# A change to a kernel

A Trainium2 kernel in raw Bass. Each change is traced through the code before it is run; then its result is given, and at the end why.

## The inputs

From the reference program:

~~~python
D_MODEL = 1024
BATCH = 1
SEQ = 256
DEPTH = 2
HEAD_DIM = 64
BLOCK = 128
LRU_WIDTH = D_MODEL // 2
LRU_BLOCKS = 8
LRU_BLOCK = LRU_WIDTH // LRU_BLOCKS
CONV_WIDTH = 4
LRU_C = 8.0
FOX_HEADS = (D_MODEL // 2) // HEAD_DIM
DIL_HEADS = (D_MODEL // 2) // HEAD_DIM
DIL_PATTERN = ((128, 1), (512, 4), (2048, 16))
SWA_Q_HEADS = (D_MODEL // 2) // HEAD_DIM
SWA_KV_HEADS = 2
SWA_WINDOW = 128
MEM_LEN = 256
XA_HEADS = 4
XA_HEAD_DIM = D_MODEL // XA_HEADS
D_FF = 4 * D_MODEL
ROPE_THETA = 10000.0
EPS = 1e-6
N_EVEN = (DEPTH + 1) // 2
N_ODD = DEPTH // 2
FOX_W = FOX_HEADS * HEAD_DIM
DIL_W = DIL_HEADS * HEAD_DIM
SWA_QW = SWA_Q_HEADS * HEAD_DIM
SWA_KW = SWA_KV_HEADS * HEAD_DIM
AB_IN = 2 * LRU_WIDTH + 3 * FOX_W + FOX_HEADS
AB_MIX = LRU_WIDTH + FOX_W
CD_IN = 3 * DIL_W + SWA_QW + 2 * SWA_KW
CD_MIX = DIL_W + SWA_QW
DEPTH_2 = 1
GRID_W = 64
N_Q_HEADS = 8
N_KV_HEADS = 2
ATTN_WIDTH = N_Q_HEADS * HEAD_DIM
KV_WIDTH = N_KV_HEADS * HEAD_DIM
Q_BLOCK = 128
DN_HEADS = 8
def setup_inputs(seed=0):
    out = dict(first_inputs(seed))
    for name, value in second_inputs(seed + 1).items():
        if name != "x":
            out[name + "_2"] = value
    return out
def setup_inputs(seed=0):
    import zlib
    import numpy as np
    out = dict(_drawn_inputs(seed))
    spreads = {}
    factors = {'lru_b_a': 8.0,
     'lru_b_i': 3.425,
     'cd_sink': 8.0,
     'xa_norm': 3.073,
     'b_ada_2': 5.005,
     'norm1_w_2': 3.358,
     'q_norm_w_2': 8.0,
     'k_norm_w_2': 8.0,
     'dn_norm_w_2': 7.719,
     'norm2_w_2': 3.332}
    for name, (base, spread) in spreads.items():
        noise = np.random.default_rng([zlib.crc32(name.encode()), seed]).standard_normal(out[name].shape)
        drawn = base * np.exp(spread * noise) if base else spread * noise
        out[name] = __import__('jax').numpy.asarray(drawn.astype(out[name].dtype))
    for name, factor in factors.items():
        out[name] = (out[name] * factor).astype(out[name].dtype)
    return out
~~~

## The kernel

This version passes the check below. Parts that the changes do not touch are left out, as marked.

~~~python
import itertools
import math
from contextlib import ExitStack
import numpy as np
import concourse.bass as bass
from concourse import mybir
F32 = mybir.dt.float32
ALU = mybir.AluOpType
ACT = mybir.ActivationFunctionType
AX = mybir.AxisListType
P = 128
S = 256
D = 1024
DC = D // P
# ... lines 15 to 18 left out
NE = 16
CAP = 2 * S // NE
# ... lines 21 to 25 left out
UNIT = DC * 512
NB = 32
COLS = {}
NCOL = 0
# ... lines 30 to 38 left out
NCON = 0
# ... lines 40 to 93 left out
def dense_units(a):
    ada_units = {}
    units = []
# ... lines 97 to 135 left out
def program(nc, a, out, plan):
    ctx = ExitStack()
    with ctx:
        def sb(name, n):
            return ctx.enter_context(nc.sbuf_tensor(name, [P, n], F32))
        def sem(name):
            return ctx.enter_context(nc.semaphore(name))
        ring = sb("ring", SLOTS * UNIT)
        xTt, hTt, side = sb("xT", DC * S), sb("hT", DC * S), sb("side", 2080)
        cols, cons, small_w = sb("cols", NCOL), sb("cons", NCON), sb("small_w", 64 + 256 + 128)
        arena, lru_w_, rtp = sb("arena", 13104), sb("lru_w", 1024), sb("root_pairs", 1024)
        more, rt, rs, sml = sb("more", 1280), sb("root", S), sb("rstd", S), sb("sml", 856)
        extra = sb("extra", UNIT)
        pb = ctx.enter_context(nc.psum_tensor("pb", [P, 8, 512], F32))
# ... lines 150 to 161 left out
        ident, ones, eps = con("ident"), con("ones"), con("eps")
# ... lines 163 to 166 left out
        xT, hT, memT = view(xTt, 0, DC, S), view(hTt, 0, DC, S), view(side, 0, DC, S)
# ... lines 168 to 214 left out
        hgT, yq, PGq = view(side, 512, 2, P), view(side, 1024, S), view(side, 1280, S)
# ... lines 216 to 223 left out
        csil, modc, g1s, g2s, wq8, hgt1 = small(8), small(48), small(8), small(8), small(1), small(8)
# ... lines 225 to 233 left out
        units = [(a["w_dense"][u], *size) for u, size in enumerate(plan[0])]
# ... lines 235 to 279 left out
        filled = [sem(f"bank_filled{i}") for i in range(8)]
# ... lines 281 to 283 left out
        x_in, mem_in, out_sent = sem("x_loaded"), sem("mem_loaded"), sem("out_sent")
# ... lines 285 to 319 left out
        fin_dve, fin_act = sem("result_chunks_vector"), sem("result_chunks_scalar")
        last_part = [sem(f"last_unit_part{i}_loaded") for i in range(4)]
# ... lines 322 to 330 left out
        marks = [0] * 8
# ... lines 332 to 336 left out
        for _s, _h in STAGES:
            FIRST_HEAD[_s] = sum(HEADS[s] for s in FIRST_HEAD)
        CAUSAL = {"fox": "m_fox", "dil": "m_dil", "swa": "m_swa"}
        FOX = [("fox", p) for p in range(4)]
        CD = [(stage, p) for stage in ("dil", "swa") for p in range(4)]
        WIDE = ("xa0", "xa1")
        FINISHED = (0, 1, 2, 3, 6, 7, 4, 5)
        HALF = (slice(0, 4), slice(4, 8))
# ... lines 345 to 350 stand in the diff
        SUMS_OF_UP = {1: ("s1", "s3", "s2", "s4")}
        def sum_count(layer, i, which):
            return 4 * (7 * layer + i - 1) + SUMS_OF_UP.get(i, ("s1", "s2", "s3", "s4")).index(which) + 1
        def weight_sums(layer, which, n):
            return 4 * (5 * layer + FIVE.index(which)) + n
# ... lines 356 to 367 left out
        def wide_sum(k):
            return wsum[2][:, k, :] if k < 3 else rs[:, :]
# ... lines 370 to 379 left out
        decays = ring[:, ASLOT * UNIT + 3584:ASLOT * UNIT + 4096]
# ... lines 381 to 384 left out
        def copied(eng, *names):
            for name in names:
                b, _, use = fillings[name]
                eng.wait_ge(freed[b], use)
# ... lines 389 to 398 left out
        def _(pe):
            at, bank, hs = [0], [0], [0]
            def fill(name, b=None):
                if b is None:
                    b = bank[0]
                    bank[0] = (b + 1) % 4
                if taken[b]:
                    pe.wait_ge(freed[b], taken[b])
                taken[b] += 1
                fillings[name] = (b, None, taken[b])
                return pb[:, b, :]
            def mark(ins, name, complete=True, u=None):
                b, _, use = fillings[name]
                marks[b] += 1
                ins.then_inc(filled[b], 1)
                if complete:
                    fillings[name] = (b, marks[b], use)
                if u is not None:
                    unit_read[u] = (b, marks[b])
            def take():
                while at[0] in ada_units:
                    at[0] += 1
                u = at[0]
                at[0] += 1
                if u in (NDENSE + ESLOT.index(R0), NDENSE + ESLOT.index(GSLOT)):
                    pe.wait_ge(halves_in, 32)
                if u < len(units) - 1:
                    pe.wait_ge(loaded[slot_of[u]], {SLOTS + 2: 32, SLOTS + 3: 48, SLOTS + 5: 96}.get(slot_of[u], 16) * nth[u])
                return slot_ap(u), u
            def mm(o, l, r, st, sp):
                return nc.tensor.matmul(o, l, r, start=st, stop=sp)
# ... lines 430 to 636 left out
            def grouped_attention(ready):
# ... lines 638 to 645 left out
                def turn(p):
                    for e in range(2):
# ... lines 648 to 650 left out
                        for kb in range(2):
                            for qb in range(2):
                                c = kb * S + qb * P
                                last = nc.tensor.transpose(ps[:, c:c + P], grouped(p, e)[0][:, qb, kb * P:(kb + 1) * P], ident)
# ... lines 655 to 666 left out
                for p in range(4):
# ... lines 668 to 670 left out
                    turn(p)
                    if p < 3:
                        scores(p + 1)
                    gates(n, 2, 4)
                    gates(n, 3, 4)
# ... lines 676 to 681 stand in the diff
                ps = fill(f"gu{e}", e % 2)
                for m in range(4):
                    if e == 0 and m == 1:
                        copied(pe, "xe00_second")
                    if m == 2 and between is not None:
# ... lines 687 to 692 stand in the diff
                        for q in range(4):
                            last = mm(ps[quad(q), :], xe[m // 2][:, 2 * (m % 2) + k, rows_:rows_ + CAP], w[k][:, 512 * q:512 * q + 512],
                                      m == 0 and k == 0, m == 3 and k == 1)
                    mark(last, f"gu{e}", m == 3, u)
            def turn_gates(e):
                pe.wait_ge(PG_ready, e + 1)
                ps = fill(f"pg{e}", 2)
                for t in range(TT):
                    last = nc.tensor.transpose(ps[:, t * P:(t + 1) * P], Pq[:, t * P:(t + 1) * P], ident)
                mark(last, f"pg{e}")
            def turn_hidden(e):
                pe.wait_ge(hg_ready, e + 1)
                ps = fill(f"ht{e}", 2)
                for c in range(2):
                    last = nc.tensor.transpose(ps[:, c * P:(c + 1) * P], hg[:, c * P:(c + 1) * P], ident)
                mark(last, f"ht{e}")
            def down(e):
                copied(pe, f"ht{e}")
                ps = fill(f"dn{e}", 3)
                for m in range(2):
                    w, u = take()
                    for i in range(4):
                        f = 4 * m + i
                        if u == NDENSE + ONCE:
# ... lines 717 to 724 stand in the diff
                                      f == 0, f == 7)
                    mark(last, f"dn{e}", m == 1, u)
            def combine(e):
                copied(pe, f"dn{e}", f"pg{e}")
# ... lines 729 to 748 stand in the diff
                u = at[0]
                at[0] += 1
                w = slot_ap(u)
                ps = [fill(f"ab_u{b}") for b in range(2)]
                for k in range(DC):
# ... lines 754 to 759 left out
                    for b in range(2):
                        for j in range(2):
                            last = nc.tensor.matmul(ps[b][:, j * S:(j + 1) * S], w[:, k, (2 * b + j) * P:(2 * b + j + 1) * P], raw_x[:, k, :],
                                                    start=k == 0 and j == 0, stop=k == DC - 1, skip_group_check=True)
# ... lines 764 to 768 left out
            for i in range(20):
                nc.tensor.matmul(pb[:, 3, 0:P], epsm, epsm, start=True, stop=True)
# ... lines 771 to 775 left out
            for k in range(DC):
                ready(k)
                last = mm(ps[0:8, 0:S], w_f[:, k, :], hT[:, k, :], k == 0, k == DC - 1)
            mark(last, "ab_f")
            columns("ab_gate", hT)
# ... lines 781 to 799 left out
            def cross_columns(layer, which, banks, middle=None):
# ... lines 801 to 810 left out
                for x in "1567423":
# ... lines 812 to 823 left out
                    for f in range(2):
                        for k in range(4):
# ... lines 826 to 828 left out
                            last = nc.tensor.matmul(ps[b][:, o:o + P], lhs[x][:, k, f * P:(f + 1) * P], rhs[x][:, k, :],
                                                    start=x in "156" and f == 0 and k == 0, stop=x not in "15" and k == 3,
                                                    skip_group_check=True)
# ... lines 832 to 881 left out
            def up_columns(layer, i, ready):
# ... lines 883 to 892 left out
                for x in "1567423":
# ... lines 894 to 905 left out
                    for f in range(2):
                        for k in range(4):
# ... lines 908 to 910 left out
                            last = nc.tensor.matmul(ps[b][:, o:o + P], lhs[x][:, k, f * P:(f + 1) * P], rhs[x][:, k, :],
                                                    start=x in "156" and f == 0 and k == 0, stop=x not in "15" and k == 3,
                                                    skip_group_check=True)
                    mark(last, name, True, u if x == "3" else None)
                    product_done["up", layer, i, x] = (banks[b], marks[banks[b]])
            def mlp(layer):
# ... lines 917 to 922 left out
                for i in range(8):
# ... lines 924 to 936 left out
                    for n in order:
# ... lines 938 to 944 left out
                        for k in range(4):
                            last = nc.tensor.matmul(pq[j[0]][:, FEAT[j[1]]], rows_[l](k), cols_[r](k),
                                                    start=g == 0 and k == 0 and n < 4, stop=g == 3 and k == 3,
                                                    skip_group_check=True)
# ... lines 949 to 961 left out
            def mixer_columns(which, banks, middle=None):
# ... lines 963 to 971 left out
                for x in "1567423":
# ... lines 973 to 984 left out
                    for f in range(2):
                        for k in range(4):
# ... lines 987 to 989 left out
                            last = nc.tensor.matmul(ps[b][:, o:o + P], lhs[x][:, k, f * P:(f + 1) * P], rhs[x][:, k, :],
                                                    start=x in "156" and f == 0 and k == 0, stop=x not in "15" and k == 3,
                                                    skip_group_check=True)
# ... lines 993 to 1382 left out
            for t in range(TT):
                last = nc.tensor.transpose(ps[0:NE, t * P:(t + 1) * P], aff[:, t, :], ident)
            mark(last, "affT")
            turn_row(1, 1)
            for q in range(4):
                fill(f"sum{q}", 4 + q)
# ... lines 1389 to 1391 left out
            for name, n, src in (("selM", 1, rw[3]), ("selT", 2, rw[2])):
                ps = fill(name)
                pe.wait_ge(sel_ready, n)
                for t in range(TT):
                    last = nc.tensor.transpose(ps[:, 16 * t:16 * t + 16], src[:, t * P:(t + 1) * P], ident[0:NE, 0:NE])
# ... lines 1397 to 1408 left out
                mark(last, "xe00_second" if g == i == 0 else f"xe{g}{i}")
            gather(0, 0, 3)
            for e in range(NE):
                gate_up(e, (lambda: gather(0, 1, 2)) if e == 0 else None)
                if e % EG == EG - 1 and e < NE - 1:
# ... lines 1414 to 1422 stand in the diff
            return pb[:, b, :], freed[b]
        def pairs(ps):
            return ps.rearrange("p (a b) -> p a b", a=2)
        def fours(ps):
            return ps.rearrange("p (a b) -> p a b", a=4)
        @block.sync
        def _(sp):
# ... lines 1430 to 1453 left out
            def load_quarters(places, at):
                for t, where, n in places:
                    sp.dma_start(t[:, where:where + n], units[NDENSE + TWICE][0][:, at:at + n]).then_inc(loaded[SLOTS + 5], 16)
                    at += n
            sp.dma_start(xT, a["xT"].rearrange("(c p) t -> p c t", p=P)).then_inc(x_in, 16)
            order = list(range(len(units)))
            order.insert(NDENSE + ESLOT.index(TSLOT), order.pop(NDENSE - 1))
            for u in order:
                w, nr, ncol = units[u]
                if u == 2:
                    sp.dma_start(lru_w_[:, :], a["lru_w"]).then_inc(lru_w_in, 16)
                    sp.dma_start(cons[:, EARLY:NCON], a["cons"][:, EARLY:NCON]).then_inc(late_in, 16)
# ... lines 1466 to 1472 left out
                if u == GATES_AT - 4:
                    sp.dma_start(extra[:, :], units[NDENSE][0]).then_inc(loaded[XSLOT], 16)
# ... lines 1475 to 1482 left out
                if u == NDENSE + ESLOT.index(SLOTS):
                    sp.wait_ge(dn_ready, 2)
                    load_quarters(QUARTERS[:4], 0)
                    sp.dma_start(cons[:, LAST:NCON], units[NDENSE + ESLOT.index(SLOTS + 2)][0][:, UNIT // 2:UNIT]).then_inc(loaded[SLOTS + 2], 16)
                    sp.dma_start(cons[:, DEAD:DEAD + 1024], units[NDENSE + ONCE][0][:, 0:1024]).then_inc(loaded[SLOTS + 3], 16)
                if u == NDENSE + ESLOT.index(LSLOT):
                    sp.wait_ge(mg_ready, 4)
                    sp.dma_start(half_unit(NDENSE + ESLOT.index(GSLOT), 1), units[NDENSE + ESLOT.index(GSLOT)][0][:, UNIT // 2:UNIT]).then_inc(halves_in, 16)
                if u == NDENSE + ESLOT.index(R0):
                    full(sp, "wo1_0")
                    sp.dma_start(half_unit(u, 0), w[:, 0:UNIT // 2]).then_inc(halves_in, 16)
                if before in ada_units:
                    sp.wait_ge(ada_ready, ada_units[before] + 1)
                elif before is not None:
                    b, m = unit_read[before]
                    sp.wait_ge(filled[b], m)
# ... lines 1499 to 1502 left out
                if u == NDENSE + ONCE:
                    full(sp, "h2_11")
                    load_quarters(QUARTERS[4:], sum(n for _, _, n in QUARTERS[:4]))
# ... lines 1506 to 1510 left out
                if u == NDENSE + ESLOT.index(SLOTS + 2):
                    sp.dma_start(arena[:, 8192:8192 + UNIT // 2], w[:, 0:UNIT // 2]).then_inc(loaded[SLOTS + 2], 16)
                    continue
                if u == NDENSE + ESLOT.index(R0):
                    sp.dma_start(half_unit(u, 1), w[:, UNIT // 2:UNIT]).then_inc(loaded[slot_of[u]], 16)
                    continue
                if u == NDENSE + ESLOT.index(GSLOT):
                    sp.dma_start(half_unit(u, 0), w[:, 0:UNIT // 2]).then_inc(loaded[slot_of[u]], 16)
                    continue
                if slot_of[u] == SLOTS + 2:
                    for i, half_ in enumerate(slot_ap(u)):
                        sp.dma_start(half_, w[:, i * UNIT // 2:(i + 1) * UNIT // 2]).then_inc(loaded[SLOTS + 2], 16)
# ... lines 1523 to 1525 left out
                if u == 0:
                    for i in range(4):
                        part = slice(i * UNIT // 4, (i + 1) * UNIT // 4)
                        sp.dma_start(t[:, at:at + UNIT][:, part], w[:, part]).then_inc(first_part[i] if i < 3 else loaded[slot_of[u]], 16)
                elif u < len(units) - 1:
                    sp.dma_start(t[:, at:at + n], w[:, 0:n]).then_inc(loaded[slot_of[u]], 16)
                else:
                    for i in range(4):
                        part = slice(i * UNIT // 4, (i + 1) * UNIT // 4)
                        sp.dma_start(t[:, at:at + UNIT][:, part], w[:, part]).then_inc(last_part[i], 16)
                if before in (up_unit[0, 0], up_unit[1, 0]):
                    full(sp, "norm_mlp0" if before == up_unit[0, 0] else "norm_mlp1")
# ... lines 1538 to 1548 stand in the diff
            pool.wait_ge(filled[b], done)
            pool.wait_ge(mn_ready, 9)
            for c in range(DC):
                nc.gpsimd.tensor_scalar(raw(c), memT[:, c, :], col("mem_norm1", c), None, ALU.mult).then_inc(mn_ready, 1)
            pool.wait_ge(pads, 2)
            nc.gpsimd.memset(s_R, 0.0).then_inc(one_ready, 1)
# ... lines 1555 to 1557 left out
            pool.wait_ge(filled[b], m)
# ... lines 1559 to 1587 left out
        def _(act):
            def fn(o, i, f, **kw):
                return nc.scalar.activation(o, i, f, **kw)
# ... lines 1591 to 1595 left out
            def copy(name, dst, src=lambda ps: ps, scale=1.0):
                ps, free = full(act, name)
                fn(dst, src(ps), ACT.Copy, scale=scale).then_inc(free, 1)
# ... lines 1599 to 1605 left out
            def pair_squares(tag, gain=None):
                for i in range(4):
                    copied(act, f"{tag}{i // 2}_{i % 2}")
                    if gain is not None:
                        fn(raw(2 * i + 1), xT[:, 2 * i + 1, :], ACT.Copy, scale=gain(2 * i + 1)).then_inc(raw_act, 1)
                    fn(sq[:, 2 * i:2 * i + 2, :], xT[:, 2 * i:2 * i + 2, :], ACT.Square).then_inc(norm_sq, 2)
            def root(tag):
                ps, free = full(act, f"norm_{tag}")
                fn(rt[:, :], ps[:, 0:S], ACT.Sqrt, scale=1.0 / D, bias=eps).then_inc(free, 1)
# ... lines 1615 to 1617 left out
            def shift(at):
                for c in range(DC):
                    shifted[0] += 1
                    act.wait_ge(hs_ready, shifted[0])
                    fn(hT[:, c, :], hT[:, c, :], ACT.Identity, bias=modc[:, at + c:at + c + 1]).then_inc(h_ready, 1)
# ... lines 1623 to 1625 left out
            def gates(n):
                ps, free = full(act, f"sg{n // 2}_{n % 2}")
                dst = (sga, sgd)[n // 4]
                fn(dst[:, 2 * (n % 4):2 * (n % 4) + 2, :], pairs(ps), ACT.Tanh, scale=0.5).then_inc(free, 1)
# ... lines 1630 to 1693 left out
            act.dma_start(cons[:, 0:EARLY], a["cons"][:, 0:EARLY]).then_inc(small_in, 16)
# ... lines 1695 to 1728 left out
            def mem_squares(i):
                if i in (1, 2):
                    act.wait_ge(mem_in, 16)
                    c = 4 * i - 4
                    fn(hT[:, c:c + 4, :], memT[:, c:c + 4, :], ACT.Square).then_inc(norm_sq, 4)
# ... lines 1734 to 1736 left out
            def first_block(layer, which):
                b, m = product_done["cross", layer, which, "1"]
                act.wait_ge(filled[b], m)
                fn(block_of(layer, which)[1], pairs(pb[:, b, :])[:, 0, :].rearrange("p (f t) -> p f t", f=2), ACT.Copy).then_inc(q1_copied, 1)
            def last_block(layer, which):
                b, _, use = fillings[f"x{which}{layer}_0"]
                act.wait_ge(out_ready, blocks_out_of(layer, which, 2))
                fn(block_of(layer, which)[0], pairs(pb[:, b, :])[:, 0, :].rearrange("p (f t) -> p f t", f=2), ACT.Copy).then_inc(freed[b], 1)
            def cross(layer, added):
# ... lines 1746 to 1753 left out
                for i in range(2):
                    b, m = product_done["value", layer, i, 0]
                    act.wait_ge(filled[b], m)
                    fn(vt[:, 0, 512 * i:512 * i + S], pb[:, b, 0:S], ACT.Copy).then_inc(vp_ready, 1)
# ... lines 1758 to 1761 left out
            def up_squares(layer, i):
                n = 7 * layer + i - 1
                fills = [fillings[f"up{layer}_{i}_{j}"] for j in range(3)]
                def product(x):
                    b, m = product_done["up", layer, i, x]
                    act.wait_ge(filled[b], m)
# ... lines 1768 to 1775 left out
                def square(z, f, t):
                    fn(hid[:, 4 * i + 2 * f:4 * i + 2 * f + 2, TOK[t]], pairs(z), ACT.Square).then_inc(hid_ready, 1)
                product("1")
                act.wait_ge(hid_ready, hid_count(layer, i - 1))
                fn(uz[0], pb[:, fills[0][0], FEAT[0]], ACT.Copy).then_inc(p1_copied, 1)
# ... lines 1781 to 1791 left out
            def mlp(layer):
                pair_squares(f"xo{layer}_", lambda c: col(f"mlp_norm{layer}", c))
                root(f"mlp{layer}")
                for n in range(2):
                    copied(act, f"up{layer}_0_{n}")
                    fn(hid[:, 2 * n:2 * n + 2, :], pairs(hrelu[:, n, :]), ACT.Square).then_inc(hid_ready, 1)
                for i in range(1, 8):
                    up_squares(layer, i)
                for i in range(2):
# ... lines 1801 to 1803 left out
                    act.wait_ge(filled[b], m)
                    ps = pb[:, b, :]
                    fn(quarters[0], ps[:, FEAT[0]], ACT.Copy).then_inc(q_copied, 1)
                    for c in FINISHED[4 * i:4 * i + 4]:
                        copied(act, f"dn{layer}_{c // 4}_{c % 4}")
                        if layer == 0:
                            fn(raw(c), xT[:, c, :], ACT.Copy, scale=col("cd_norm", c)).then_inc(raw_act, 1)
                            fn(sq[:, c, :], xT[:, c, :], ACT.Square).then_inc(norm_sq, 1)
                        else:
                            fn(sq[:, c, :], xT[:, c, :], ACT.Square)
                            fn(raw(c), xT[:, c, :], ACT.Square, scale=col("final_norm", c)).then_inc(norm_sq, 2)
# ... lines 1815 to 1817 left out
            def first_of_mixer(which, scale):
                b, m = product_done["mixer", which, "1"]
                act.wait_ge(filled[b], m)
                fn(mixer_block(which)[1], pb[:, b, FEAT[0]].rearrange("p (f t) -> p f t", f=2), ACT.Copy, scale=scale).then_inc(m1_copied, 1)
            def last_of_mixer(which, scale):
                b, _, use = fillings[f"cd_{which}0"]
                act.wait_ge(mout_ready, 2 * (MIXER.index(which) // 2) + 2)
                fn(mixer_block(which)[0], pb[:, b, FEAT[0]].rearrange("p (f t) -> p f t", f=2), ACT.Copy, scale=scale).then_inc(freed[b], 1)
            def swap_halves(r):
                for p in range(0, P, 32):
                    other = p + 32 if p % 64 == 0 else p - 32
                    fn(ROTATED[r][p:p + 32], zr[other:other + 32, 2 * r:2 * r + 2, :], ACT.Copy).then_inc(swapped, 1)
# ... lines 1830 to 1838 left out
            act.wait_ge(filled[b], m)
            fn(vt[:, 0, FEAT[0]], pb[:, b, FEAT[0]], ACT.Copy).then_inc(mv_copied, 1)
# ... lines 1841 to 1851 left out
            fn(rt[:, :], ps[:, 0:S], ACT.Sqrt, scale=1.0 / D, bias=eps2).then_inc(free, 1)
            ps, free = full(act, "norm_final")
            fn(raw(1), ps[:, 0:S], ACT.Sqrt, scale=1.0 / D, bias=eps).then_inc(free, 1)
# ... lines 1855 to 1922 left out
            for i in range(2):
                ps, _ = full(act, f"dz{i}")
                fn(dzt[:, 2 * i:2 * i + 2, :], pairs(ps), ACT.Tanh, scale=0.5).then_inc(dzt_ready, 1)
# ... lines 1926 to 1958 left out
            for c in range(DC):
# ... lines 1960 to 1962 left out
                fn(sq[:, c, :], xT[:, c, :], ACT.Square).then_inc(norm_sq, 1)
            copy("router_parts", rs[:, :], lambda ps: ps[:, 0:S])
            ps, _ = full(act, "router")
            fn(root_tok, ps[:, 32:34], ACT.Sqrt, scale=1.0 / D, bias=eps).then_inc(rt_root, 1)
# ... lines 1967 to 1974 left out
            def gathered(g, i):
                ps, free = full(act, f"xe{g}{i}")
                for c in range(4):
# ... lines 1978 to 1981 left out
                    ins = fn(xe[i][:, c, :], ps[:, c * P:(c + 1) * P], ACT.Identity, bias=modc[:, 24 + k:25 + k])
                ins.then_inc(free, 1)
            copy("gt2_rows", rs[:, :], lambda ps: ps[:, 0:S])
            gathered(0, 0)
            for e in range(NE):
                ps, _ = full(act, f"gu{e}")
                fn(tg, ps[:, 0:S], ACT.Tanh, scale=0.5).then_inc(eth_ready, 1)
                if e % EG == EG - 1 and e < NE - 1:
                    gathered(1 + e // EG, 0)
# ... lines 1991 to 1999 stand in the diff
            steps = [0]
            def link(ins):
                steps[0] += 1
                ins.then_inc(dve_step, 1)
                dve.wait_ge(dve_step, steps[0])
            def invert(tag):
                copied(dve, f"norm_{tag}")
                link(V.reciprocal(rs[:, :], rt[:, :]))
            def by_rstd(n):
                return rs[:, :].unsqueeze(1).broadcast_to([P, n, S])
            def norm(tag, gain, dst=None, signal=None):
                invert(tag)
                for c in range(DC):
                    V.scalar_tensor_tensor((hT if dst is None else dst)[:, c, :], xT[:, c, :], gain(c), rs[:, :],
                                           ALU.mult, ALU.mult).then_inc(h_ready if signal is None else signal, 1)
            def shifted_norm(tag, gain):
                invert(tag)
                for c in range(DC):
                    V.scalar_tensor_tensor(hT[:, c, :], xT[:, c, :], gain[:, c:c + 1], rs[:, :], ALU.mult, ALU.mult
                                           ).then_inc(hs_ready, 1)
            def add(tag, gain=None):
                for i in range(4):
                    name = f"{tag}{i // 2}_{i % 2}"
                    ps, free = full(dve, name)
                    V.tensor_tensor(xT[:, 2 * i:2 * i + 2, :], xT[:, 2 * i:2 * i + 2, :], pairs(ps), ALU.add).then_inc(free, 1)
                    if gain is not None:
                        copied(dve, name)
                        V.tensor_scalar(raw(2 * i), xT[:, 2 * i, :], gain(2 * i), None, ALU.mult).then_inc(raw_ready, 1)
# ... lines 2028 to 2074 left out
            def grouped_attention(between):
                h0 = FIRST_HEAD["gqa"]
                for p in range(4):
                    for e in range(2):
                        n = h0 + 2 * p + e
                        ps, free = full(dve, f"s{n}")
                        V.tensor_reduce(grouped(p, e)[1], pairs(ps), AX.X, ALU.max, negate=True).then_inc(mx_ready, 1)
# ... lines 2082 to 2090 left out
            def attention(stage, between=None):
                h0, heads = FIRST_HEAD[stage], HEADS[stage]
                def row_max(h):
                    n = h0 + h
                    ps, free = full(dve, f"s{n}")
                    V.tensor_reduce(nmx[:, n % 2, :], pairs(ps), AX.X, ALU.max, negate=True).then_inc(mx_ready, 1)
# ... lines 2097 to 2115 left out
            for c in range(DC):
                V.tensor_scalar(raw_x[:, c, :], xT[:, c, :], col("ab_norm", c), None, ALU.mult).then_inc(raw_x_ready, 1)
# ... lines 2118 to 2132 left out
            for i in range(2):
                ps, free = full(dve, f"ab_u{i}")
                dve.wait_ge(pads, 1)
                V.tensor_tensor(up[:, 2 * i:2 * i + 2, 3:3 + S], pairs(ps), by_rstd(2), ALU.mult).then_inc(free, 1)
# ... lines 2137 to 2176 left out
            def sum_memory():
# ... lines 2178 to 2180 left out
                V.tensor_tensor(hT[:, 0, :], hT[:, 0, :], hT[:, 1, :], ALU.add).then_inc(sum_ready, 1)
            paired(FOX, sum_memory)
            invert("mem")
            for c in range(DC):
                V.scalar_tensor_tensor(raw(c), memT[:, c, :], col("mem_norm0", c), rs[:, :], ALU.mult, ALU.mult).then_inc(mn_ready, 1)
# ... lines 2186 to 2231 left out
            def after_product(layer, which, x):
# ... lines 2233 to 2236 left out
                dve.wait_ge(filled[b], done)
# ... lines 2238 to 2297 left out
            def collect_values(layer, i):
# ... lines 2299 to 2302 left out
                for n in (4, 5, 6):
                    b, done = product_done["value", layer, i, n]
                    dve.wait_ge(filled[b], done)
# ... lines 2306 to 2329 left out
            def rectify(layer, n):
                ps, free = full(dve, f"up{layer}_0_{n}")
                V.scalar_tensor_tensor(pairs(hrelu[:, n, :]), pairs(ps), 0.0, by_rstd(2), ALU.max, ALU.mult).then_inc(free, 1)
            def up_product(layer, i, x):
                b, m = product_done["up", layer, i, x]
                dve.wait_ge(filled[b], m)
# ... lines 2336 to 2383 left out
            def mlp(layer):
# ... lines 2385 to 2421 left out
                for at, c in enumerate(FINISHED):
# ... lines 2423 to 2427 left out
                    V.tensor_tensor(xT[:, c, :], xT[:, c, :], ps[:, 0:S], ALU.add).then_inc(free, 1)
# ... lines 2429 to 2435 left out
                    V.tensor_scalar(raw_n1[:, c, 0:S], xT[:, c, :], gg[:, c:c + 1], None, ALU.mult).then_inc(raw_n1_ready, 1)
# ... lines 2437 to 2441 left out
            def prepare(layer, i):
# ... lines 2443 to 2445 left out
                def used(n):
                    if i:
                        b, m = product_done[layer, i - 1, n]
                        dve.wait_ge(filled[b], m)
                def combine(o, x, y, op, last=True):
                    ins = V.tensor_tensor(o, x, y, op)
                    if last:
                        ins.then_inc(ws_ready, 1)
# ... lines 2454 to 2474 left out
            def collect(layer, i):
                banks = [fillings[f"pq{layer}_{i}_{j}"][0] for j in range(4)]
                ps = [pb[:, b, :] for b in banks]
                def product(n):
                    b, m = product_done[layer, 4 * i + 3, n]
                    dve.wait_ge(filled[b], m)
# ... lines 2481 to 2510 left out
            def rotate(name, z, dst, cs, sn, ta, tb):
# ... lines 2512 to 2514 left out
                V.tensor_tensor(tb, pairs(ps), both(sn), ALU.mult).then_inc(free, 1)
# ... lines 2516 to 2520 left out
            def after_mixer(which, x):
                b, done = product_done["mixer", which, x]
                dve.wait_ge(filled[b], done)
# ... lines 2524 to 2647 left out
            for c in range(DC):
                V.scalar_tensor_tensor(hT[:, c, :], xT[:, c, :], gg[:, c:c + 1], rs[:, :], ALU.mult, ALU.mult).then_inc(hs_ready, 1)
# ... lines 2650 to 2652 left out
            for f in range(4):
                ps, _ = full(dve, f"dk{f}")
                V.tensor_copy(dk_shift[:, f:f + 1], ps[:, S:S + 1])
                V.tensor_tensor(cp[:, 4 + f, 2:2 + S], ps[:, 0:S], rs[:, :], ALU.mult).then_inc(dk_scaled, 1)
# ... lines 2657 to 2729 left out
            for r in (2, 3, 0, 1):
                ps, free = full(dve, f"l2{r}")
                z = cv[:, 2 * r:2 * r + 2, :]
                V.scalar_tensor_tensor(z, z, 0.0625 if r < 2 else 0.5, pairs(ps), ALU.mult, ALU.mult).then_inc(free, 1)
# ... lines 2734 to 2740 left out
            for r in range(3):
                ps, free = full(dve, f"qn{r}")
                z = PAIRS[r]
                V.scalar_tensor_tensor(z, z, wq8 if r < 2 else col("k_norm"), pairs(ps), ALU.mult, ALU.mult).then_inc(free, 1)
# ... lines 2745 to 2811 left out
            def open_gate(tag, b):
# ... lines 2813 to 2816 left out
                V.scalar_tensor_tensor(z, z, 1.0, pairs(ps), ALU.add, ALU.mult).then_inc(free, 1)
# ... lines 2818 to 2833 left out
            for r in range(2):
                ps, free = full(dve, f"on{r}")
                o = d_o[:, 2 * r:2 * r + 2, :]
                V.scalar_tensor_tensor(o, o, col("dn_norm"), pairs(ps), ALU.mult, ALU.mult).then_inc(free, 1)
# ... lines 2838 to 2846 left out
            for i, name in enumerate(("wo0_0", "wo0_1", "wo1_0", "wo1_1", "wo1_2")):
# ... lines 2848 to 2854 left out
                for c in two:
                    V.tensor_scalar(hT[:, c, :], xT[:, c, :], g2s[:, c:c + 1], None, ALU.mult).then_inc(h_ready, 1)
# ... lines 2857 to 2892 left out
            for e0, n in ((0, EG), (EG, NE - EG)):
                V.tensor_tensor(Ph[:, :, e0 * CAP:(e0 + n) * CAP].rearrange("p t (e r) -> p t e r", e=n),
                                con("slot").unsqueeze(1).unsqueeze(1).broadcast_to([P, TT, n, CAP]),
                                selc[:, :, e0:e0 + n].unsqueeze(3).broadcast_to([P, TT, n, CAP]), ALU.is_equal).then_inc(P_ready, 1)
            dve.wait_ge(P_ready, 2)
            def gated(e):
                V.tensor_tensor(Pq.rearrange("p (t q r) -> p t q r", t=TT, q=4),
                                Ph[:, :, e * CAP:(e + 1) * CAP].unsqueeze(2).broadcast_to([P, TT, 4, CAP]),
                                aff[:, :, e:e + 1].unsqueeze(3).broadcast_to([P, TT, 4, CAP]), ALU.mult).then_inc(PG_ready, 1)
            gated(0)
            ps, free = full(dve, "xe01")
            for c in range(4):
                ins = V.tensor_scalar(xe[1][:, c, :], ps[:, c * P:(c + 1) * P], modc[:, 28 + c:29 + c], None, ALU.add)
            ins.then_inc(free, 1)
            for e in range(NE):
                dve.wait_ge(eth_ready, e + 1)
                ps, free = full(dve, f"gu{e}")
# ... lines 2910 to 2912 left out
                                       ALU.mult, ALU.mult).then_inc(hg_ready, 1)
                dve.wait_ge(hg_ready, e + 1)
                V.nop().then_inc(free, 1)
                if e + 1 < NE:
                    full(dve, f"pg{e}")
# ... lines 2918 to 2928 stand in the diff
    a = {k: np.asarray(v) for k, v in inputs.items()}
    def as_cols(v):
        return v.reshape(-1, P).T
    def spread(v):
        return np.broadcast_to(v.reshape(1, -1), (P, v.size))
# ... lines 2934 to 2952 left out
    def as_chunks(w):
        return w.reshape(DC, P, -1).transpose(1, 0, 2).reshape(P, -1)
    def grouped(w):
        return np.concatenate([w[:, 0:64], w[:, 0:64], w[:, 64:128], w[:, 64:128], w[:, 128:256]], axis=1)
    arrays = {
        "xT": np.ascontiguousarray(a["x"][0].T), "memT": np.ascontiguousarray(a["mem"][0].T),
        "cols": np.ascontiguousarray(np.concatenate([packed[n] for n in COLS], axis=1)),
        "cons": constants(),
        "small_w": np.ascontiguousarray(np.concatenate([
            as_chunks(a["ab_w_in"][0][:, 2560:2568]), as_chunks(a["w_router_2"][0]),
            as_chunks(a["w_in_2"][0][:, 2816:2848])], axis=1)),
        "lru_w": lru_w.reshape(P, -1),
    }
# ... lines 2966 to 2973 stand in the diff
    weights["w_ada_T"] = a["w_ada_2"][0].T.reshape(-1, DC, P).transpose(0, 2, 1).reshape(-1, D)
    weights["cd_w_kv"] = grouped(a["cd_w_in"][0][:, 2048:2304])
    weights["w_kv_2"] = grouped(a["w_in_2"][0][:, 512:768])
    units, ada_units, gates_at = dense_units(weights)
    arrays["w_dense"] = np.zeros((len(units), P, UNIT), np.float32)
    for u, (w, r0, nr, c0, ncol) in enumerate(units):
        part = w[r0:r0 + nr, c0:c0 + ncol].reshape(nr // P, P, ncol).transpose(1, 0, 2)
        if u == len(units) - 1:
            part = part.reshape(P, DC, 2, S).transpose(0, 2, 1, 3)
        arrays["w_dense"][u, :, :nr // P * ncol] = part.reshape(P, -1)
    plan = ([(nr, ncol) for _, _, nr, _, ncol in units], ada_units, gates_at)
    nc = bacc.Bacc("TRN2", target_bir_lowering=False, num_devices=1, dynamic_dma_scratch_size=256)
    feeds = {f"in_{k}": np.ascontiguousarray(v) for k, v in arrays.items()}
    aps = {k: nc.dram_tensor(f"in_{k}", v.shape, F32, kind="ExternalInput").ap() for k, v in arrays.items()}
    out = nc.dram_tensor("out", (D, S), F32, kind="ExternalOutput").ap()
# ... lines 2989 to 2991 left out
~~~

## The check

Each version is built for the chip and then run in the instruction-level simulator with its race detector on. The run must end, and the outputs must be finite and agree with the reference within bounds. A version can fail by a data race, a semaphore race, a deadlock, NaN or inf, wrong values, a read of memory that it has not written, or a refusal by the build. The simulator fills memory that was never written with NaN and refuses most reads of bytes that still belong to an earlier tile.

## Change 1, to the kernel above

~~~diff
--- before.py
+++ after.py
@@ -345,6 +345,7 @@
         TOK = (slice(0, P), slice(P, S))
         FEAT = (slice(0, S), slice(S, 2 * S))
         product_done, down_unit, value_unit, up_unit = {}, {}, {}, {}
+        summed = {}
         cross_unit, mixer_unit = {}, {}
         MIXER = ("kc", "vc", "qd")
         FIVE, THREE = ("k", "v0", "v1", "q0", "q1"), ("k", "q0", "q1")
@@ -676,6 +677,10 @@
                     weigh(p)
             def quad(q):
                 return slice(CAP * q, CAP * q + CAP)
+            def keep_busy(n):
+                copied(pe, f"gu{NE - 2}")
+                for i in range(n):
+                    nc.tensor.matmul(pb[:, 0, :], ident, cons[:, 0:512], start=True, stop=True)
             def gate_up(e, between=None):
                 if e % EG == 0:
                     copied(pe, f"xe{e // EG}0")
@@ -687,6 +692,8 @@
                         between()
                     if m == 2 and e % EG == 0:
                         copied(pe, f"xe{e // EG}1")
+                    if e == NE - 1 and m:
+                        keep_busy(3)
                     w, u = take()
                     rows_ = CAP * (e % EG)
                     for k in range(2):
@@ -717,8 +724,6 @@
                             part = (w[0], w[1][:, 0:1024], w[1][:, 1024:2048], w[2])[i].rearrange("p (q n) -> p q n", q=4)
                         elif u != NDENSE + TWICE:
                             part = w[i // 2].rearrange("p (f q n) -> p f q n", f=2, q=4)[:, i % 2]
-                        if u == len(units) - 1:
-                            pe.wait_ge(last_part[i], 16)
                         for q in range(4):
                             piece = w[4 * i + q] if u == NDENSE + TWICE else part[:, q, :]
                             last = mm(ps[quad(q), 0:S], hgT[:, f % 2, (f // 2) * CAP:(f // 2 + 1) * CAP], piece,
@@ -729,20 +734,41 @@
                 for q in range(4):
                     for c in range(2):
                         last = nc.tensor.matmul(pb[:, 4 + q, c * S:(c + 1) * S], yq[quad(q), c * P:(c + 1) * P],
-                                                PGq[quad(q), :], start=False, stop=e == NE - 1, skip_group_check=True)
-                    if e == NE - 1:
-                        mark(last, f"sum{q}")
+                                                PGq[quad(q), :], start=False, stop=False, skip_group_check=True)
+            def combine_half(c):
+                copied(pe, f"last{c}", f"pg{NE - 1}")
+                for q in range(4):
+                    ins = nc.tensor.matmul(pb[:, 4 + q, c * S:(c + 1) * S], yq[quad(q), c * P:(c + 1) * P], PGq[quad(q), :],
+                                           start=False, stop=True, skip_group_check=True)
+                    mark(ins, f"sum{q}")
+                    summed[q, c] = marks[4 + q]
+            def down_by_features(e):
+                copied(pe, f"ht{e}")
+                for c in range(2):
+                    w, u = take()
+                    ps = fill(f"last{c}", 3 if c == 0 else 0)
+                    for f in range(8):
+                        if c == 1 and f % 2 == 0:
+                            pe.wait_ge(last_part[f // 2], 16)
+                        part = w[f // 4].rearrange("p (f q n) -> p f q n", f=4, q=4)[:, f % 4]
+                        for q in range(4):
+                            ins = mm(ps[quad(q), 0:P], hgT[:, f % 2, (f // 2) * CAP:(f // 2 + 1) * CAP], part[:, q, :],
+                                     f == 0, f == 7)
+                        if c == 1 and f == 1:
+                            combine_half(0)
+                    mark(ins, f"last{c}", True, u)
+                combine_half(1)
             def begin_sums(quarters):
                 for q in quarters:
                     for c in range(2):
-                        last = nc.tensor.matmul(pb[:, 4 + q, c * S:(c + 1) * S], ident, xT[:, 2 * q + c, :], start=c == 0, stop=False,
+                        last = nc.tensor.matmul(pb[:, 4 + q, c * S:(c + 1) * S], ident, xT[:, 4 * c + q, :], start=c == 0, stop=False,
                                                 skip_group_check=True)
                 return last
             def gate_rows():
                 ps = fill("gt2_rows", 3)
                 for q in range(4):
                     for c in range(2):
-                        last = mm(ps[quad(q), c * P:(c + 1) * P], modc[:, 40 + 2 * q + c:41 + 2 * q + c].broadcast_to([P, CAP]), ident,
+                        last = mm(ps[quad(q), c * P:(c + 1) * P], modc[:, 40 + 4 * c + q:41 + 4 * c + q].broadcast_to([P, CAP]), ident,
                                   True, True)
                 mark(last, "gt2_rows")
             def first_unit():
@@ -1414,9 +1440,14 @@
                     gather(1 + e // EG, 0, 2)
                     gather(1 + e // EG, 1, (e + 1) % 2)
                 turn_gates(e)
+                if e == NE - 1:
+                    keep_busy(1)
                 turn_hidden(e)
-                down(e)
-                combine(e)
+                if e == NE - 1:
+                    down_by_features(e)
+                else:
+                    down(e)
+                    combine(e)
         def full(eng, name):
             b, m, _ = fillings[name]
             eng.wait_ge(filled[b], m)
@@ -1538,11 +1569,15 @@
                     sp.dma_start(c_row, c_d.rearrange("p k -> (p k)").unsqueeze(0).broadcast_to([P, D])).then_inc(c_row_in, 16)
                 if u == GATES_AT:
                     store_blocks()
+            rows_out = out.rearrange("(c p) t -> p c t", p=P)
+            sp.wait_ge(fin_dve, 2)
+            sp.wait_ge(fin_act, 2)
+            sp.dma_start(rows_out[:, 0:4, :], hT[:, 0:4, :]).then_inc(out_sent, 16)
             for i in range(2):
-                sp.wait_ge(fin_dve, i + 1)
-                sp.wait_ge(fin_act, i + 1)
-                sp.dma_start(out.rearrange("(c p) t -> p c t", p=P)[:, 4 * i:4 * i + 4, :], hT[:, 4 * i:4 * i + 4, :]).then_inc(out_sent, 16)
-            sp.wait_ge(out_sent, 32)
+                sp.wait_ge(fin_dve, 3 + i)
+                sp.wait_ge(fin_act, 3 + i)
+                sp.dma_start(rows_out[:, 4 + 2 * i:6 + 2 * i, :], hT[:, 4 + 2 * i:6 + 2 * i, :]).then_inc(out_sent, 16)
+            sp.wait_ge(out_sent, 48)
         @block.gpsimd
         def _(pool):
             b, done = product_done["mixer", "qd", "3"]
@@ -1991,9 +2026,10 @@
                     gathered(1 + e // EG, 1)
                 copy(f"pg{e}", PGq, lambda ps: ps[:, 0:S])
                 copy(f"ht{e}", hgT, lambda ps: ps[:, 0:S].rearrange("p (c n) -> p c n", c=2))
-            for i in (1, 3):
-                ps, _ = full(act, f"sum{i}")
-                fn(hT[:, 2 * i:2 * i + 2, :], pairs(ps), ACT.Copy).then_inc(fin_act, 1)
+            for c in range(2):
+                for q in (1, 3):
+                    act.wait_ge(filled[4 + q], summed[q, c])
+                    fn(hT[:, 4 * c + q, :], pb[:, 4 + q, c * S:(c + 1) * S], ACT.Copy).then_inc(fin_act, 1)
         @block.vector
         def _(dve):
             V = nc.vector
@@ -2918,11 +2954,15 @@
                     gated(e + 1)
                 if e == 0:
                     copied(dve, "gt2_rows")
-                ps, free = full(dve, f"dn{e}")
-                V.tensor_tensor(yq, ps[:, 0:S], rs[:, :], ALU.mult).then_inc(free, 1)
-            for i in (0, 2):
-                ps, _ = full(dve, f"sum{i}")
-                V.tensor_copy(hT[:, 2 * i:2 * i + 2, :], pairs(ps)).then_inc(fin_dve, 1)
+                if e < NE - 1:
+                    ps, free = full(dve, f"dn{e}")
+                    V.tensor_tensor(yq, ps[:, 0:S], rs[:, :], ALU.mult).then_inc(free, 1)
+            for c in range(2):
+                ps, free = full(dve, f"last{c}")
+                V.tensor_tensor(yq[:, c * P:(c + 1) * P], ps[:, 0:P], rs[:, c * P:(c + 1) * P], ALU.mult).then_inc(free, 1)
+                for q in (0, 2):
+                    dve.wait_ge(filled[4 + q], summed[q, c])
+                    V.tensor_copy(hT[:, 4 * c + q, :], pb[:, 4 + q, c * S:(c + 1) * S]).then_inc(fin_dve, 1)
 def kernel(**inputs):
     import concourse.bacc as bacc
     from concourse.bass_utils import run_bass_kernel_spmd
@@ -2966,8 +3006,9 @@
     up = np.stack([a["w_gate_2"][0], a["w_up_2"][0]], axis=1).reshape(NE, 2, 4, 2, P, 4, S)
     arrays["w_experts"] = np.concatenate([
         up.transpose(0, 2, 4, 3, 5, 1, 6).reshape(NE, 4, P, UNIT),
-        a["w_down_2"][0].reshape(NE, 2, 4, P, D).transpose(0, 1, 3, 2, 4).reshape(NE, 2, P, UNIT)],
+        a["w_down_2"][0].reshape(NE, 2, 4, P, 2, 4, P).transpose(0, 1, 3, 2, 5, 4, 6).reshape(NE, 2, P, UNIT)],
         axis=1).reshape(NE * 6, P, UNIT)
+    arrays["w_experts"][NE * 6 - 2:] = a["w_down_2"][0][NE - 1].reshape(DC, P, 2, 4, P).transpose(2, 1, 0, 3, 4).reshape(2, P, UNIT)
     weights = {name: a[name][0] for name in ("ab_w_in", "ab_w_out", "cd_w_in", "cd_w_out", "w_in_2",
                                              "w_attn_up_2", "w_dn_up_2", "w_o_2")}
     weights |= {name: a[name] for name in ("xa_w_q", "xa_w_kv", "xa_w_o", "mlp_w_up", "mlp_w_down")}
~~~

### Trace

1. Diff inventory, in order.
- New dict `summed`.
- `keep_busy(n)`: waits for the release of `gu14`, then runs n matmuls of `ident` by `cons[:, 0:512]` into bank 0.
- `gate_up(15)` calls `keep_busy(3)` at m = 1, 2, 3.
- `down` loses its `last_part` wait.
- `combine` loses `stop` and the `sum{q}` marks.
- New `combine_half(c)` (banks 4 to 7) and `down_by_features` (`last0` in bank 3, `last1` in bank 0).
- `begin_sums` and `gate_rows` index feature chunk 4c+q instead of 2q+c.
- Main loop: expert 15 takes the new path, with `keep_busy(1)` between its turns.
- Sync: three output DMAs, and waits on `fin_dve`, `fin_act`, `out_sent` 48.
- ACT and DVE tails: four single-chunk copies each; DVE also does two half `yq` products.
- Host: new down-weight layout, with a separate layout for the last two units.

2. Layout, experts 0 to 14. `reshape(NE,2,4,P,2,4,P)` has axes (e,m,i,p,c,q,n), and the transpose gives (e,m,p,i,q,c,n). Each i holds 4*256 = 1024 columns, and piece q holds c*128+n, which is feature 512c+128q+n. `down` writes it to `ps[quad(q), 0:S]`. `combine` sends `yq[quad(q), c*P:(c+1)*P]`, chunk 4c+q, to bank 4+q half c. `begin_sums` seeds that half with `xT[:, 4 * c + q, :]`, and `gate_rows` uses `modc` column 40+4c+q in the same place. These agree.

3. Layout, expert 15. `reshape(DC,P,2,4,P).transpose(2,1,0,3,4)` gives (c,p,f,q,n), 8*4*128 = 4096 = UNIT columns. Each half of `w` has 2048 = 4*4*128, so `w[f // 4]` rearranged and taken at `f % 4` is hidden chunk f. The `hgT` index (f%2, f//2) is the one `down` uses. Could unit 94 or 95 have the odd TWICE form of 16 pieces? The printed load of those quarters comes before later expert units, and the last unit loads as one `t[:, at:at+UNIT]`. `ESLOT` is left out, so unit 94's slot is not fully visible.

4. Are the four last parts waited for correctly? Part i is 1024 columns, and each f takes 512, so part f//2 covers f. Waits fall at f = 0, 2, 4, 6 of c = 1. For c = 0, `take()` waits on `loaded`. The wait removed from `down` applied only to the last unit, which `down` no longer meets.

5. `keep_busy`. Bank 0 last held `gu14` (14 % 2 = 0). DVE waits `eth_ready` 15 first, and its `V.nop().then_inc(free, 1)` follows `dve.wait_ge(hg_ready, e + 1)`. So `copied(pe, "gu14")` covers all these reads. `gu15` accumulates in bank 1, and `start=True` clears only bank 0, so its sums survive. No gather follows e = 15. No deadlock: `turn_hidden(14)` already needed hg14. Output is 512 fp32, exactly one bank; both operands are in SBUF. Might a DMA be writing `cons[:, 0:512]`? Later writes go to `LAST:NCON` (2048 columns at the end) and `DEAD:DEAD+1024`, whose `loaded` count 48 is waited for in `take()`. `DEAD` is not printed, but that unit is an earlier one.

6. PE tail by hand. `fill("last0", 3)` waits for `dn14`'s release. 32 matmuls follow, with start at f = 0 per quadrant, and the last one marks bank 3. `fill("last1", 0)` waits for `gu14`'s count; the dummy matmuls precede on PE, whose matmuls complete in order. After f = 1, `combine_half(0)` waits on `last0` and `pg15`. It writes other banks, so the open group in bank 0 keeps its bits. Then f = 2 to 7, mark `last1`, `combine_half(1)`.

7. DVE tail. Expert 15 skips `dn`. `full(dve, "last0")` is met after `combine(14)` on PE, so overwriting `yq[:, 0:P]` does not touch unfinished reads. `last1`'s mark follows `combine_half(0)`, and it writes the other `yq` half. `rs[:, c*P:(c+1)*P]` matches `gate_rows`. Each increments its bank's `freed` once, the `use` that `copied` wants. ACT's write of `PGq` for 15 waits for `pg15`, also marked after `combine(14)`.

8. Counts. `summed[q,0]` is the mark after half 0 and `summed[q,1]` one more; only PE increments `filled[4+q]`, so no other increment can meet either wait. DVE gives chunks 0, 2, 4, 6 and ACT 1, 3, 5, 7. Waits at 2 and 2 cover chunks 0-3, at 3 chunks 4-5, at 4 chunks 6-7. Three DMAs give 48. DVE's half-0 waits need only `last0`, so no cycle forms with `combine_half(1)`.

9. Do reads of half 0 meet PE's half-1 writes in one bank? DVE's copies of banks 4 and 6 precede its `last1` product in its FIFO, which releases `combine_half(1)`. ACT's copies of banks 5 and 7 only increment `fin_act`, and PE never waits on it. Bytes are disjoint (0:256 against 256:512), but the Trainium skill's PSUM page says a collision goes by bank and quadrant, not address. No semaphore orders this pair. In time, 24 matmuls, a mark, a DVE product and a release lie between, far longer than two 256-column ACT copies. An overlap needs a stalled ACT, whose prior work, the `ht15` copy, is already finished. The existing kernel has a similar form: `fn(uz[0], pb[:, fills[0][0], FEAT[0]], ACT.Copy)` starts after product "1" while PE has further products for the same three banks, though the waits there are partly left out. This remains a real hazard for a checker that orders whole banks without regard to time.

10. Is early writing of `hT[:, 0:4]` safe while unit 95 is still read? `hT` has 2048 columns and the last unit is a contiguous 4096, so it is not there. `yq`, `PGq` and `hgT` are in `side`. Gathers ended before expert 15.

11. `begin_sums` now reads chunks q and 4+q. The `sum{q}` fills come after `affT`, itself after the router over all eight chunks, so every `xT` chunk is final. The exact calls are left out.

12. Weighing. Layouts, counts, releases and DMA ranges close. The riskiest new access is ACT's half-0 read of banks 5 and 7 beside `combine_half(1)`: bytes are disjoint, and `copied(pe, f"last{c}", ...)` places the PE writes much later, though without ordering them against ACT. A pass is the likelier forecast, with a data race as the alternative.

Verdict before the run: it passes the check (chance of passing: 69 in 100).

### Result

The version failed with a data race.

~~~text
PsumBankConflict: PSUM bank conflict (core 0): PE WRITE(pb) and the earlier Activation READ(pb) both use PSUM bank 5, partitions 0-31, and nothing orders them: the earlier instruction is Activation instruction #649 and engine PE is only synchronized with Activation instructions through #648.
Prior Instruction I-8403 : ACT Activation wait:S[bank_filled5]>=77 out=[dt.float32@hT_set+256:[[2048, 128], [1, 256]]] in=[dt.float32@pb_set+2560:[[4096, 128], [1, 256]], 0, 1, 0] func=ActivationFunctionType.Copy  update:S[result_chunks_scalar]++1
Current Instruction I-6672 :  PE Matmult out=[dt.float32@pb_set+2816:[[4096, 128], [1, 256]]] in=[dt.float32@side_set+67840:[[2080, 32], [1, 256]], dt.float32@side_set+67712:[[2080, 32], [1, 128]]] start_tensor_calc=False stop_tensor_calc=True tile_size=(32, 128) tile_position=(32, 0)  update:S[bank_filled5]++1
~~~

## Trying a fix

Step 9 found this fault. The message's PE write at `pb_set+2816` is `combine_half(1)` in bank 5; Activation #649, waiting on `bank_filled5` at 77, reads its first half. PE is synchronized only through #648. Waiting for `fin_act` 2 covers both ACT copies, banks 5 and 7.

~~~diff
--- before.py
+++ after.py
@@ -738,4 +738,6 @@
             def combine_half(c):
                 copied(pe, f"last{c}", f"pg{NE - 1}")
+                if c == 1:
+                    pe.wait_ge(fin_act, 2)
                 for q in range(4):
                     ins = nc.tensor.matmul(pb[:, 4 + q, c * S:(c + 1) * S], yq[quad(q), c * P:(c + 1) * P], PGq[quad(q), :],
~~~

The wait puts ACT's first two copies before every second-half write. ACT's third and fourth increments need marks that PE makes after the wait, so neither the count nor a cycle threatens. Banks 4 and 6 are ordered by DVE's later `last1` release. The remaining risk is an error the race hid in the new weight layout, the output DMAs or a left-out line; it weighs little, since those parts close by hand. Chance of passing: 92 in 100.

The patched version passed the check.

The run confirms that ordering ACT's first two copies before the second-half writes clears the conflict, and the check reported no other fault behind it; the patched version was not run on a chip. The patch cures the fault. It gives up only the overlap of those copies with the last `combine_half(1)` matmuls, and holds bank 4's write too, which no ACT copy needs.

## Why change 1 failed

The PSUM page of the Trainium skill decides it: accesses of two engines to one bank and quadrant must be ordered, whatever the address, since the chip neither arbitrates nor stalls. An overlap there would do harm; whether these two meet in time was not run. Before change 1 each `sum{q}` was marked after its bank's last matmul, so no write followed the read.

The trace in hindsight. Step 9 named the exact pair and wrote "No semaphore orders this pair", then set it aside: "far longer than two 256-column ACT copies". Elapsed time was taken for an order, although the check runs a race detector and fails a version for a data race. In the failing version the printed `copied` line names only `last1` and `pg15`, and ACT's tail copies increment only `fin_act`, which only the sync engine waits for. That already decided the case. The likeness to the `uz[0]` copy proved nothing, since it was not shown to be unordered.

Step 12 repeated the error by leaning on disjoint bytes, which step 9 had just said do not matter, and on a write that comes much later.

Step 8 was also loose: DVE's half-0 copies need more than `last0`. They need `combine_half(0)`, which waits for `pg15` and follows the first eight `last1` matmuls and their `last_part[0]` wait. None of these waits on the copies, so its finding of no cycle stands, and the patched version ran to its end.

To carry over. When a final PSUM read is split so that it starts before the last matmul into the same bank, check for each reading engine that a wait, or a chain of waits through other engines, puts the read before TensorE's next write to the same quadrants of that bank; disjoint columns and a long gap in time supply no order.
